# A change to a kernel

A Trainium2 kernel in raw Bass. Each change is traced through the code before it is run; then its result is given, and at the end why.

## The inputs

From the reference program:

~~~python
D_MODEL = 1024
BATCH = 1
SEQ = 1024
DEPTH = 1
DEC_BATCH = 8
DEC_SEQ = 1
PAST_LEN = 256
PAGE_SIZE = 128
HEAD_DIM = 64
DIL_PAIRS = ((128, 1), (512, 4), (2048, 16))
N_DIL = 3
H_G = D_MODEL // 256
N_A_HEADS = N_DIL * H_G
H_B = D_MODEL // 128
A_W = N_A_HEADS * HEAD_DIM
B_W = H_B * HEAD_DIM
N_IN = 3 * A_W + 3 * B_W + 2 * D_MODEL
BLK = 128
Q_BLK = 128
ALIBI_MAX = 8.0
SB_BIAS_INIT = -6.0
N_GROUPS = 4
E_PER = 8
N_EXPERTS = N_GROUPS * E_PER
TOP_K = 2
D_EXPERT = D_MODEL // 2
PLE_DIM = 256
EPS = 1e-6
kernel_name = 'dilated_stickbreak_hmoe_decoder_step'
_drawn_inputs = setup_inputs
def setup_inputs(seed: int = 0) -> dict:
    key = jax.random.key(seed)
    ks = iter(jax.random.split(key, 40))
    nrm = lambda shape, scale: jax.random.normal(next(ks), shape, jnp.float32) * scale
    gain = lambda shape: 1.0 + nrm(shape, 0.02)
    n_pages = PAST_LEN // PAGE_SIZE
    used = DEC_BATCH * n_pages
    n_pool = used + max(1, used // 4)
    page_table = jax.random.permutation(next(ks), n_pool)[:used].reshape(DEC_BATCH, n_pages).astype(jnp.int32)
    return {
        'x_prompt': nrm((BATCH, SEQ, D_MODEL), 1.0),
        'x_sample': nrm((DEC_BATCH, DEC_SEQ, D_MODEL), 1.0),
        'cache_win1': nrm((DEPTH, DEC_BATCH, min(DIL_PAIRS[0][0], PAST_LEN), 2, H_G, HEAD_DIM), 1.0),
        'cache_win2': nrm((DEPTH, DEC_BATCH, min(DIL_PAIRS[1][0], PAST_LEN), 2, H_G, HEAD_DIM), 1.0),
        'cache_win3': nrm((DEPTH, DEC_BATCH, min(DIL_PAIRS[2][0], PAST_LEN), 2, H_G, HEAD_DIM), 1.0),
        'cache_sb': nrm((DEPTH, n_pool, PAGE_SIZE, 2, H_B, HEAD_DIM), 1.0),
        'page_table': page_table,
        'p_prompt': nrm((DEPTH, BATCH, SEQ, PLE_DIM), 1.0),
        'p_sample': nrm((DEPTH, DEC_BATCH, DEC_SEQ, PLE_DIM), 1.0),
        'g_mix': gain((DEPTH, D_MODEL)),
        'w_in': nrm((DEPTH, D_MODEL, N_IN), D_MODEL ** -0.5),
        'w_oa': nrm((DEPTH, H_G * HEAD_DIM, D_MODEL), (H_G * HEAD_DIM) ** -0.5),
        'w_ob': nrm((DEPTH, B_W, D_MODEL), B_W ** -0.5),
        'b_sb': SB_BIAS_INIT + nrm((DEPTH, H_B), 0.5),
        'w_out': nrm((DEPTH, D_MODEL, D_MODEL), D_MODEL ** -0.5),
        'g_moe': gain((DEPTH, D_MODEL)),
        'w_rg': nrm((DEPTH, D_MODEL, N_GROUPS), D_MODEL ** -0.5),
        'b_rg': nrm((DEPTH, N_GROUPS), 0.01),
        'w_re': nrm((DEPTH, D_MODEL, N_GROUPS * E_PER), D_MODEL ** -0.5),
        'b_re': nrm((DEPTH, N_GROUPS * E_PER), 0.01),
        'w_up': nrm((DEPTH, N_EXPERTS, D_MODEL, D_EXPERT), D_MODEL ** -0.5),
        'w_gate': nrm((DEPTH, N_EXPERTS, D_MODEL, D_EXPERT), D_MODEL ** -0.5),
        'w_down': nrm((DEPTH, N_EXPERTS, D_EXPERT, D_MODEL), D_EXPERT ** -0.5),
        'g_ple': gain((DEPTH, D_MODEL)),
        'w_pg': nrm((DEPTH, D_MODEL, D_MODEL), D_MODEL ** -0.5),
        'w_pp': nrm((DEPTH, PLE_DIM, D_MODEL), PLE_DIM ** -0.5),
        'g_final': gain((D_MODEL,)),
    }
def setup_inputs(seed=0):
    import zlib
    import numpy as np
    out = dict(_drawn_inputs(seed))
    spreads = {}
    factors = {'g_mix': 2.838,
     'b_sb': 2.972,
     'b_rg': 24.183,
     'b_re': 13.815,
     'g_ple': 59.159,
     'g_final': 7.838,
     'cache_sb': 8.0,
     'g_moe': 3.97}
    for name, (base, spread) in spreads.items():
        noise = np.random.default_rng([zlib.crc32(name.encode()), seed]).standard_normal(out[name].shape)
        drawn = base * np.exp(spread * noise) if base else spread * noise
        out[name] = __import__('jax').numpy.asarray(drawn.astype(out[name].dtype))
    for name, factor in factors.items():
        out[name] = (out[name] * factor).astype(out[name].dtype)
    return out
~~~

## The kernel

This version passes the check below. Parts that the changes do not touch are left out, as marked.

~~~python
from contextlib import ExitStack
import concourse.bass as bass
from concourse import mybir
F32 = mybir.dt.float32
F32R = mybir.dt.float32r
I32 = mybir.dt.int32
ALU = mybir.AluOpType
ACT = mybir.ActivationFunctionType
AX = mybir.AxisListType.X
P = 128
D = 1024
KD = D // P
SEQ = 1024
DEC = 8
NT = SEQ + DEC
QT = SEQ // P
# ... lines 17 to 19 left out
DIL = ((128, 1), (512, 4), (2048, 16))
A_W = N_DIL * H_G * HD
B_W = H_B * HD
# ... lines 23 to 25 left out
CA, CB = A_W // P, B_W // P
NSPLIT = 3
NS = NT // NSPLIT
# ... lines 29 to 37 left out
ASG = 2 * NT
# ... lines 39 to 47 left out
def need(eng, sem, value):
    if not isinstance(value, int) or value > 0:
        eng.wait_ge(sem, value)
def looped(eng, n, step):
    step(0)
    with eng.Fori(1, n) as it:
        step(it)
# ... lines 55 to 59 left out
def rows(t):
    return P if t < QT else DEC
def products(pe, out, w_high, w_low, m_high, m_low, first, last):
    pe.matmul(out, w_low, m_high, start=first, stop=False)
    pe.matmul(out, w_high, m_low, start=False, stop=False)
    return pe.matmul(out, w_high, m_high, start=False, stop=last)
def norm_in(nc, g, x_of):
    ctx = ExitStack()
    with ctx:
        sb = lambda n, s, d=F32: ctx.enter_context(nc.sbuf_tensor(n, s, d))
        sem = lambda n: ctx.enter_context(nc.semaphore(n))
# ... lines 71 to 78 left out
        tp = [ctx.enter_context(nc.psum_tensor(f"n_tp{j}", [P, KD, P], F32)) for j in range(2)]
        x_in = [sem(f"n_x_in{j}") for j in range(R)]
        gm_in, ssq, mean, root, inv, scaled, turned, stored = map(sem, (
# ... lines 82 to 84 left out
        def _(sp):
            with nc.allow_non_contiguous_dma(reason="1024 gains, once"):
                sp.dma_start(gm[:, :], g["g_mix"].rearrange("a (k p) -> p (a k)", p=P)).then_inc(gm_in, 16)
            for t in range(TT):
                if t >= R:
                    sp.wait_ge(scaled, t - R + 1)
                sp.dma_start(xt[0:rows(t), t % R, :], x_of(t)).then_inc(x_in[t % R], 16)
        @block.scalar
        def _(act):
            for t in range(TT):
                r = rows(t)
# ... lines 96 to 103 left out
        def _(dve):
            dve.wait_ge(gm_in, 16)
            for t in range(TT + 1):
                if t < TT:
                    r = rows(t)
                    dve.wait_ge(ssq, t + 1)
                    dve.tensor_scalar(rt[0:r, t:t + 1], ss[0:r, t:t + 1], 1.0 / D, EPS, ALU.mult,
                                      ALU.add).then_inc(mean, 1)
                    dve.wait_ge(root, t + 1)
                    dve.reciprocal(rstd[0:r, t:t + 1], rt[0:r, t:t + 1]).then_inc(inv, 1)
                    dve.wait_ge(inv, t + 1)
                    if t >= 2:
                        dve.wait_ge(turned, t - 1)
                    dve.tensor_scalar(xn[0:r, t % 2, :], xt[0:r, t % R, :], rstd[0:r, t:t + 1], None,
                                      ALU.mult).then_inc(scaled, 1)
                if t >= 1:
                    u = t - 1
                    r = rows(u)
                    dve.wait_ge(turned, u + 1)
                    dve.tensor_tensor(g["u"][:, :, u * P:u * P + r], tp[u % 2][:, :, 0:r],
                                      gm[:, :].unsqueeze(2).to_broadcast([P, KD, r]),
                                      ALU.mult).then_inc(stored, 1)
        @block.tensor
        def _(pe):
            pe.wait_ge(g["ident_set"], 2)
            for t in range(TT):
                r = rows(t)
                pe.wait_ge(scaled, t + 1)
                if t >= 2:
                    pe.wait_ge(stored, t - 1)
                for k in range(KD):
                    last = pe.transpose(tp[t % 2][:, k, 0:r], xn[0:r, t % 2, k * P:(k + 1) * P],
                                        g["ident"][0:r, 0:r])
                last.then_inc(turned, 1)
        @block.gpsimd
        def _(pool):
            pool.memset(g["ident"][:, :], 0.0).then_inc(g["ident_set"], 1)
            pool.wait_ge(g["ident_set"], 1)
            pool.affine_select(out=g["ident"][:, :], in_=g["ident"][:, :], compare_op=ALU.not_equal, fill=1.0,
                               base=0, pattern=[[-1, P]], channel_multiplier=1).then_inc(g["ident_set"], 1)
def project(nc, g):
    ctx = ExitStack()
    with ctx:
        sb = lambda n, s, d=F32: ctx.enter_context(nc.sbuf_tensor(n, s, d))
        sem = lambda n: ctx.enter_context(nc.semaphore(n))
        w = sb("p_w", [P, 2, KD, P])
        wh = sb("p_wh", [P, 2, KD, P], F32R)
        wl = sb("p_wl", [P, 2, KD, P], F32R)
        zc = sb("p_zc", [P, 2, NT])
# ... lines 153 to 209 stand in the diff
                act.wait_ge(w_in[b], it * 16 + 16)
                need(act, acc_full, (it - 1) * 2 * NSPLIT + (b + 1) * NSPLIT)
                act.activation(wh[:, b, :, :], w[:, b, :, :], ACT.Copy).then_inc(wh_full, 1)
            cut(0, 0)
# ... lines 214 to 270 stand in the diff
    def unit(it, j, lag):
        p_, x = (it, j - lag) if j >= lag else (it - 1, j - lag + size)
        return p_, x // QT, x % QT, it * size + (j - lag)
    def there(it, j, lag):
        return not isinstance(it, int) or 0 <= it * size + j - lag < n * size
    def passes(eng, step, lag):
        for j in range(size):
            step(0, j)
        with eng.Fori(1, n) as it:
            for j in range(size):
                step(it, j)
        for j in range(lag):
            step(n, j)
    return unit, passes, there
def window_rows(g):
    ztok = g["ztok"]
    GW = H_G * HD
    jobs = [(f"win{x + 1}", min(DIL[x][0], SEQ), A_W + x * GW, 2 * A_W + x * GW, GW) for x in range(N_DIL)]
    jobs.append(("sb", SEQ, 3 * A_W + B_W, 3 * A_W + 2 * B_W, B_W))
    moves = []
    for name, m, kc, vc, width in jobs:
        for group, lo, hi in (("prompt", SEQ - m, SEQ), ("sample", SEQ, NT)):
            dst = g["out_" + name + "_" + group]
            for x, c in enumerate((kc, vc)):
                moves.append((dst[:, x, :], ztok[lo:hi, c:c + width]))
    return moves
def stick_and_gates(nc, g, c0):
    ctx = ExitStack()
    with ctx:
        sb = lambda n, s, d=F32: ctx.enter_context(nc.sbuf_tensor(n, s, d))
        sem = lambda n: ctx.enter_context(nc.semaphore(n))
        ps = lambda n, s: ctx.enter_context(nc.psum_tensor(n, s, F32))
        ORDER = (7, 0, 6, 1, 5, 2, 4, 3)
        PAIRS = H_B // 2
        STEPS = PAIRS * QT
        U = 2 * STEPS
        ZB, WB, HALF = 7, 3, 512
        FOLD, EXP, SCAN, RISE, TURN, VALUES, EVICT = 1, 2, 3, 4, 5, 6, 7
        LAST = U + EVICT
        CH = 2 * KD - c0
        M = KD * 3
        CHUNK = M * NSPLIT
        q = (g["opening"]["q"], g["opening"]["q1"])
# ... lines 314 to 317 left out
        z = sb("s_z", [P, ZB, SEQ])
        w = sb("s_w", [P, WB, SEQ])
        r = (g["opening"]["r0"], sb("s_r", [P, SEQ]))
        aT = sb("s_aT", [P, 2, SEQ])
# ... lines 322 to 325 left out
        S = ps("s_S", [P, 2, HALF])
        tp = [ps(f"s_tp{j}", [P, 512]) for j in range(2)]
        O = [ps(f"s_O{j}", [P, 512]) for j in range(2)]
        acc = [ps(f"s_g_acc{j}", [P, 512]) for j in range(2)]
        const, kept = sem("s_const"), sem("s_kept")
        s_full, z_full, masked, r_full, w_full, e_full, t_full, cum_full, al_full, a_full = map(sem, (
            "s_s_full", "s_z_full", "s_masked", "s_r_full", "s_w_full", "s_e_full", "s_t_full",
            "s_cum_full", "s_al_full", "s_a_full"))
        tp_full, tp_read, o_full, o_read = map(sem, ("s_tp_full", "s_tp_read", "s_o_full", "s_o_read"))
# ... lines 335 to 337 left out
        gwh_full, gwl_full, acc_full, gate_full = map(sem, ("s_wh_full", "s_wl_full", "s_acc_full", "s_gate_full"))
        ident, zT, ztok, obT, uh, ul, gT = (g[n] for n in ("ident", "zT", "ztok", "obT", "uh", "ul", "gT"))
        CQ, CK, COLV = 3 * CA, 3 * CA + CB, 3 * A_W + 2 * B_W
        ztv = ztok[0:SEQ, :].rearrange("(t p) n -> p t n", p=P)
        win_v = g["w_in"].rearrange("a (k p) n -> p (a k) n", p=P)
# ... lines 343 to 357 left out
        first, count, n_tp = {}, {}, 0
        for s in range(LAST + 1):
            if live(s, TURN):
                u = s - TURN
                first[u], count[u] = n_tp, len(turn_groups(unit(u)[2] + 1))
# ... lines 363 to 370 left out
        evict_at = [min(done_at((n + 1) * M) + (n >= 8), LAST) for n in range(CH * NSPLIT)]
# ... lines 372 to 374 left out
        def _(sp):
            def load(p_):
                b = p_ % 2
                need(sp, o_full, (p_ - 1) * QT)
                sp.dma_start(q[b][:, :], zT[CQ + p_, :, 0:SEQ]).then_inc(qkv_in[b], 16)
                sp.dma_start(k[b][:, :], zT[CK + p_, :, 0:SEQ]).then_inc(qkv_in[b], 16)
                sp.dma_start(v[b][:, :, :], ztv[:, :, COLV + p_ * P:COLV + (p_ + 1) * P]).then_inc(qkv_in[b], 16)
                sp.dma_start(bias[b][:, :], g["b_sb"][:, 2 * p_:2 * p_ + 2].broadcast_to([P, 2])).then_inc(qkv_in[b], 16)
            def load_gate(c):
                need(sp, gwl_full, c)
                sp.dma_start(gw[:, :, :], win_v[:, :, QKV + (c0 + c) * P:QKV + (c0 + c + 1) * P]).then_inc(gw_in, 16)
            load(1)
# ... lines 387 to 389 left out
            for s in range(LAST + 1):
                if s >= 3 and rows_out:
                    dst, src = rows_out.pop(0)
                    sp.dma_start(dst, src).then_inc(kept, 16)
# ... lines 394 to 396 left out
                if s >= VALUES and (s - VALUES) % (2 * QT) == 0 and 1 <= (s - VALUES) // (2 * QT) < PAIRS - 1:
                    load((s - VALUES) // (2 * QT) + 1)
                for c in range(CH):
                    if evict_at[c * NSPLIT + NSPLIT - 1] == s:
                        sp.wait_ge(gate_full, (c + 1) * NSPLIT)
# ... lines 402 to 404 left out
            sp.wait_ge(kept, n_kept)
        @block.tensor
        def _(pe):
# ... lines 408 to 417 left out
            def turn(u):
                pe.wait_ge(a_full, u + 1)
                for n, (t0, m) in enumerate(turn_groups(unit(u)[2] + 1)):
                    need(pe, tp_read, first[u] + n - 1)
                    for t in range(m):
                        last = pe.transpose(tp[(first[u] + n) % 2][:, t * P:(t + 1) * P],
                                            z[:, u % ZB, (t0 + t) * P:(t0 + t + 1) * P], ident[:, :])
                    last.then_inc(tp_full, 1)
            def values(st):
                p_, i = st // QT, ORDER[st % QT]
                u = 2 * st + 1
                pe.wait_ge(tp_read, first[u] + count[u])
# ... lines 430 to 436 left out
            def gates(m0, m1):
                for m in range(m0, m1):
                    grp, x = divmod(m, M)
                    c, s = divmod(grp, NSPLIT)
# ... lines 441 to 447 left out
                    last = pe.matmul(acc[grp % 2][:, 0:NS], lhs[:, c % 2, kk, :], rhs[:, kk, t], start=(x == 0),
                                     stop=(x == M - 1), skip_group_check=True)
                    if x == M - 1:
                        last.then_inc(acc_full, 1)
            for s in range(LAST + 1):
# ... lines 453 to 458 left out
                if live(s, TURN):
                    turn(s - TURN)
# ... lines 461 to 463 left out
        def _(act):
            act.preload_act_table_set("natural_log_exp_and_others")
            def cut(c):
                act.wait_ge(gw_in, 16 * (c + 1))
                need(act, acc_full, (c - 1) * NSPLIT)
                act.activation(gwh[:, c % 2, :, :], gw[:, :, :], ACT.Copy).then_inc(gwh_full, 1)
            def evict(grp):
                c, s = divmod(grp, NSPLIT)
                if s == 0:
                    need(act, g_out[c % 2], 16 * (c // 2))
                act.wait_ge(acc_full, grp + 1)
                act.activation(gate[:, c % 2, s * NS:(s + 1) * NS], acc[grp % 2][:, 0:NS], ACT.Copy).then_inc(gate_full, 1)
            for s in range(LAST + 1):
# ... lines 477 to 484 left out
                if s < U and piece(s // 2, s % 2) > 0:
                    st, c = divmod(s, 2)
                    n = piece(st, c)
                    for b in range(2):
                        u = 2 * st + b
                        act.wait_ge(s_full, z_first[st, c] + b + 1)
                        if c == 0 and u >= ZB:
                            act.wait_ge(tp_full, first[u - ZB] + count[u - ZB])
# ... lines 493 to 506 left out
                for grp in range(CH * NSPLIT):
# ... lines 508 to 517 left out
        def _(dve):
# ... lines 519 to 522 left out
            for s in range(LAST + 1):
# ... lines 524 to 556 left out
                if live(s, TURN):
                    u = s - TURN
                    need(dve, o_full, u // 2)
                    for n, (t0, m) in enumerate(turn_groups(unit(u)[2] + 1)):
                        dve.wait_ge(tp_full, first[u] + n + 1)
                        dve.tensor_copy(aT[:, u % 2, t0 * P:(t0 + m) * P],
                                        tp[(first[u] + n) % 2][:, 0:m * P]).then_inc(tp_read, 1)
def dilated(nc, g):
    ctx = ExitStack()
    with ctx:
        sb = lambda n, s, d=F32: ctx.enter_context(nc.sbuf_tensor("d_" + n, s, d))
        sem = lambda n: ctx.enter_context(nc.semaphore("d_" + n))
        ps = lambda n, s: ctx.enter_context(nc.psum_tensor("d_" + n, s, F32))
        PAIRS = H_G // 2
        STRIDE = DIL[1][1]
        UNITS = 2 * QT
        TOTAL = PAIRS * UNITS
# ... lines 574 to 600 left out
        at = lambda lag: {score_step(a) + lag: a for a in range(TOTAL)}
# ... lines 602 to 616 left out
        acc = sb("acc", [P, PAIRS, SEQ])
# ... lines 618 to 629 left out
        S = [[ps(f"S{n}{b}", [P, 512]) for b in range(2)] for n in range(2)]
        tp = [ps(f"tp{b}", [P, 512]) for b in range(2)]
# ... lines 632 to 636 left out
        drawn, kept, bias_step, bias_set = map(sem, ("drawn", "kept", "bias_step", "bias_set"))
        s_full, row_full, joint_step, nm_full, p_full, tp_full, o_full, oa_read, ob_read, fin = map(sem, (
            "s_full", "row_full", "joint_step", "nm_full", "p_full", "tp_full", "o_full", "oa_read",
            "ob_read", "fin"))
        nat_full, nat_kept, far_full, sum_full, total_step, inv_full, inv_kept = map(sem, (
# ... lines 642 to 649 left out
        ident, zT, ztok, oaT = g["ident"], g["zT"], g["ztok"], g["oaT"]
# ... lines 651 to 658 left out
        def load_qk(eng, p_, x):
            c = x * PAIRS + p_
            eng.dma_start(q[:, p_, x, :], zT[c, :, 0:SEQ]).then_inc(qk_in[p_][x], 16)
            eng.dma_start(k[:, p_, x, :], zT[CA + c, :, 0:SEQ]).then_inc(qk_in[p_][x], 16)
# ... lines 663 to 674 left out
        def _(sp):
# ... lines 676 to 681 left out
            def classes_out(p_, src, at, dst, out_sem, in_sem):
                for b in range(2):
                    sp.dma_start(classes(p_, at)[:, b, :, :], by_class(src, p_)[:, b, :, :]).then_inc(out_sem, 16)
                sp.wait_ge(out_sem, 32)
                sp.dma_start(dst, natural(p_, at)).then_inc(in_sem, 16)
            for x in range(N_DIL):
                load_qk(sp, 0, x)
            with nc.allow_non_contiguous_dma(reason="maxima and sums in another order"):
# ... lines 690 to 693 left out
                for p_ in range(PAIRS):
# ... lines 695 to 699 left out
                    for b in range(2):
                        sp.dma_start(inv[b * HD:(b + 1) * HD, p_, :],
                                     maxes[p_, 3, b, :].unsqueeze(0).broadcast_to([HD, SEQ])).then_inc(n_in[p_][1], 16)
        @block.gpsimd
        def _(pool):
            pool.iota(dist[:, :], pattern=[[-1, BAND]], base=P, channel_multiplier=1).then_inc(drawn, 1)
            pool.wait_ge(bias_step, 3)
            for x in range(N_DIL):
                pool.affine_select(out=md[:, x, :], in_=md[:, x, :], compare_op=ALU.is_ge, fill=NEG, base=P,
                                   pattern=[[-1, BAND]], channel_multiplier=1).then_inc(kept, 1)
            for x in range(2):
                pool.wait_ge(kept, x + 1)
                pool.affine_select(out=md[:, x, :], in_=md[:, x, :], compare_op=ALU.is_ge, fill=NEG,
                                   base=REACH[x] - P, pattern=[[1, BAND]], channel_multiplier=-1).then_inc(kept, 1)
        @block.tensor
        def _(pe):
# ... lines 716 to 729 left out
            def turn(a):
                p_, u = place(a)
                for b in range(2):
                    pe.wait_ge(p_full, 2 * a + b + 1)
                    need(pe, pT_full[b], a)
                    for t in range(width(u) // P):
                        c = START[u] + t * P
                        last = pe.transpose(tp[b][:, t * P:(t + 1) * P], row[:, b, c:c + P], ident[:, :])
                    last.then_inc(tp_full, 1)
# ... lines 739 to 773 left out
            def natural_rows(p_):
                pe.wait_ge(row_full, 2 * (p_ * UNITS + QT))
                pe.transpose(nat_ps, mst[:, p_, 0, :, :], ident[:, :]).then_inc(nat_full, 1)
            def far_maxima(p_):
                pe.wait_ge(m_in[p_][1], 16)
                pe.transpose(far_ps, mrows[:, p_, 1, :], ident[0:ROWS, 0:ROWS]).then_inc(far_full, 1)
            def far_sums(p_):
                pe.wait_ge(n_in[p_][0], 16)
                pe.transpose(sum_ps, drows[:, p_, 0, :], ident[0:ROWS, 0:ROWS]).then_inc(sum_full, 1)
            def inverse_rows(p_):
                pe.wait_ge(total_step, 2 * (p_ + 1))
                pe.transpose(inv_ps, total[:, p_, :, :], ident[:, :]).then_inc(inv_full, 1)
# ... lines 786 to 805 left out
        def _(act):
# ... lines 807 to 811 left out
            for s in range(LAST):
                if s in at_evict and place(at_evict[s])[1] < QT:
# ... lines 814 to 816 left out
                    act.activation(acc[:, p_, queries(u)], O[a % 2][:, 0:P], ACT.Copy).then_inc(oa_read, 1)
                if s in at_turn:
# ... lines 819 to 821 left out
                    act.wait_ge(tp_full, 2 * a + 2)
                    act.activation(pT[:, a % 2, 1, 0:n], tp[1][:, 0:n], ACT.Copy).then_inc(pT_full[1], 1)
# ... lines 824 to 832 left out
        def _(dve):
# ... lines 834 to 844 left out
            dve.wait_ge(kept, 5)
# ... lines 846 to 850 left out
            for s in range(LAST):
# ... lines 852 to 861 left out
                if s in at_turn:
# ... lines 863 to 865 left out
                    dve.wait_ge(tp_full, 2 * a + 1)
                    dve.tensor_copy(pT[:, a % 2, 0, 0:n], tp[0][:, 0:n]).then_inc(pT_full[0], 1)
                if s in at_score:
                    a = at_score[s]
                    p_, u = place(a)
                    for b in range(2):
                        dve.wait_ge(s_full, 2 * a + b + 1)
                        if p_:
                            dve.wait_ge(tp_full, 2 * (a - UNITS) + b + 1)
# ... lines 875 to 906 left out
                if s in at_done:
# ... lines 908 to 910 left out
                    dve.tensor_tensor(oaT[:, p_, 0:SEQ], acc[:, p_, :], inv[:, p_, :], ALU.mult).then_inc(fin, 1)
def decode_and_gates(nc, g, chunks):
    ctx = ExitStack()
    with ctx:
        sb = lambda n, s, d=F32: ctx.enter_context(nc.sbuf_tensor(n, s, d))
        sem = lambda n: ctx.enter_context(nc.semaphore(n))
        ps = lambda n, s: ctx.enter_context(nc.psum_tensor(n, s, F32))
# ... lines 918 to 923 left out
        GROUPS = chunks * NSPLIT
# ... lines 925 to 961 left out
        acc = [ps(f"g_acc{j}", [P, 512]) for j in range(3)]
# ... lines 963 to 968 left out
        cleared, kq_in, v_in, pool_step, bias_set, dve_step, scored, s_full, sT_full, row_full, p_full, pn_full, \
            pT_full, pT_read, oT_full, done = map(sem, (
# ... lines 971 to 973 left out
        table_in, ev_in, eq_in, ebias_in, multiplied, es_full, esT_full, z_full, w_full, t_full, \
            al_full, a_full, aT_full, aT_read, eoT_full = map(sem, (
# ... lines 976 to 978 left out
        ek_in = [sem(f"e_k_in{b}") for b in range(DEC)]
        gw_in = [sem(f"g_w_in{j}") for j in range(2)]
        g_out = [sem(f"g_g_out{j}") for j in range(2)]
        gwh_full, gwl_full, acc_full, gate_full = map(sem, ("g_wh_full", "g_wl_full", "g_acc_full", "g_gate_full"))
        pages = g["cache_sb"].rearrange("a n k c h d -> (a n) k c (h d)")
        n_pool = pages.shape[0]
        ident, ztok, oaT, obT, uh, ul, gT = (g[n] for n in ("ident", "ztok", "oaT", "obT", "uh", "ul", "gT"))
        win_v = g["w_in"].rearrange("a (k p) n -> p (a k) n", p=P)
        tok = ztok[SEQ:NT, :]
        block = ctx.enter_context(nc.Block())
        def cached(eng, dst, cache_at, x, done_sem):
            p0, n, step = ((0, P, 1), (0, N1, DIL[1][1]), (N1, N2, DIL[2][1]))[x]
            c = g[f"cache_win{x + 1}"]
            src = c[0, :, 0:n * step:step, cache_at, :, :].rearrange("b n h d -> n b (h d)")
            eng.dma_start(dst[p0:p0 + n, min(x, 1), :, :], src).then_inc(done_sem, 16)
        def own_row(eng, dst, own_at, x, done_sem):
# ... lines 995 to 997 left out
        def _(sp):
            def query(x):
                p0, n = ((0, P), (0, N1), (N1, N2))[x]
                q = tok[:, x * GW:(x + 1) * GW].unsqueeze(0)
                sp.dma_start(Q[p0:p0 + n, min(x, 1), :, :], q.broadcast_to([n, DEC, GW])).then_inc(kq_in, 16)
            def load_page(dst, b, x, at, done_sem):
# ... lines 1004 to 1034 left out
            sp.wait_ge(es_full, DEC * PG)
            sp.dma_start(o["q"][:, :], g["zT"][3 * CA, :, 0:SEQ]).then_inc(o["qkv_in"][0], 16)
# ... lines 1037 to 1269 left out
def merge(nc, g):
    ctx = ExitStack()
    with ctx:
        sb = lambda n, s, d=F32: ctx.enter_context(nc.sbuf_tensor(n, s, d))
        sem = lambda n: ctx.enter_context(nc.semaphore(n))
        KA, KB = 2, CB
        KO = KA + KB
        PASSES = KD // 2
# ... lines 1278 to 1286 left out
        bank = [[ctx.enter_context(nc.psum_tensor(f"m_{n}{j}", [P, 512], F32)) for n in ("ya", "yb")]
                for j in range(3)]
        w_in = [sem(f"m_w_in{j}") for j in range(2)]
        g_in = [sem(f"m_g_in{j}") for j in range(2)]
        full, wh_full, wl_full, oh_full, ol_full, sig_full, part_full, merged, mh_full, ml_full = map(sem, (
# ... lines 1292 to 1299 left out
        def _(sp):
            def load(it, b):
                f = it * 2 + b
                need(sp, wl_full, (it - 1) * 2 + b + 1)
                for lo, hi, t in ((0, KA, "w_oa"), (KA, KO, "w_ob")):
                    sp.dma_start(w[:, b, lo:hi, :], kp(t)[:, :, bass.ds(f * P, P)]).then_inc(w_in[b], 16)
                need(sp, part_full, ((it - 1) * U + (b + 1) * NSPLIT) * 2)
                for x in range(2):
                    sp.dma_start(gate[:, b, x, :], gT[bass.ds(f + x * KD, 1), :, :]
                                 .rearrange("a p n -> (a p) n")).then_inc(g_in[b], 16)
# ... lines 1310 to 1315 left out
        def _(pe):
            def step(it):
                for b in range(2):
                    pe.wait_ge(wl_full, it * 2 + b + 1)
                    for s in range(NSPLIT):
                        j = b * NSPLIT + s
                        need(pe, part_full, it * (2 * U) + (2 * j - 4))
                        t = slice(s * NS, (s + 1) * NS)
                        for k in range(KO):
                            if isinstance(it, int) and j == 0:
                                pe.wait_ge(ol_full, k + 1)
                            last = products(pe, bank[j % 3][k >= KA][:, 0:NS], wh[:, b, k, :], wl[:, b, k, :],
                                            oh[:, k, t], ol[:, k, t], k in (0, KA), k in (KA - 1, KO - 1))
                        last.then_inc(full, 1)
# ... lines 1330 to 1358 left out
        def _(dve):
# ... lines 1360 to 1367 left out
            def step(it, more=True):
                for b in range(2):
                    dve.wait_ge(sig_full, it * 2 + b + 1)
                    for s in range(NSPLIT):
                        j = b * NSPLIT + s
                        dve.wait_ge(full, it * U + j + 1)
                        need(dve, merged, it * U + (j - 1))
                        for x in range(2):
                            dve.tensor_tensor(part[:, j % 2, x, :], gate[:, b, x, s * NS:(s + 1) * NS],
                                              bank[j % 3][x][:, 0:NS], ALU.mult).then_inc(part_full, 1)
                    if more:
                        cut(it + 1, b)
                    for s in range(NSPLIT):
                        j = b * NSPLIT + s
                        dve.wait_ge(mh_full, it * U + (j + 1))
                        dve.tensor_tensor(place(mTl, it, b, s), summed[:, j, :], place(mTh, it, b, s), ALU.subtract)\
                            .then_inc(ml_full, 1)
# ... lines 1385 to 1387 left out
        def _(pool):
            def step(it):
                for j in range(U):
                    pool.wait_ge(part_full, it * (2 * U) + (2 * j + 2))
                    need(pool, ml_full, (it - 1) * U + (j + 1))
                    pool.tensor_tensor(summed[:, j, :], part[:, j % 2, 0, :], part[:, j % 2, 1, :],
                                       ALU.add).then_inc(merged, 1)
            looped(pool, PASSES, step)
def residual(nc, g, x_of):
    ctx = ExitStack()
    with ctx:
        sb = lambda n, s, d=F32: ctx.enter_context(nc.sbuf_tensor(n, s, d))
        sem = lambda n: ctx.enter_context(nc.semaphore(n))
        ps = lambda n, s: ctx.enter_context(nc.psum_tensor(n, s, F32))
        RING = 4
# ... lines 1403 to 1413 left out
        acc = [ps(f"r_acc{j}", [P, D]) for j in range(2)]
        tp = ps("r_tp", [P, KD, P])
        lg = ps("r_lg", [P, 64])
        w_in = [sem(f"r_w_in{j}") for j in range(RING)]
        wh_full, wl_full = sem("r_wh_full"), sem("r_wl_full")
        x_in = [sem(f"r_x_in{j}") for j in range(2)]
        small_in, acc_full, h_full, ssq, mean, root, inv, u2_full, tp_full, u2T_full, lg_full, lg_read, cleared = \
            map(sem, ("r_small_in", "r_acc_full", "r_h_full", "r_ssq", "r_mean", "r_root", "r_inv", "r_u2_full",
                      "r_tp_full", "r_u2T_full", "r_lg_full", "r_lg_read", "r_cleared"))
        u2, logit, mTh, mTl, ident = g["u2"], g["logit"], g["mTh"], g["mTl"], g["ident"]
# ... lines 1424 to 1527 left out
def route(nc, g):
    ctx = ExitStack()
    with ctx:
        sb = lambda n, s, d=F32: ctx.enter_context(nc.sbuf_tensor("t_" + n, s, d))
        sem = lambda n: ctx.enter_context(nc.semaphore("t_" + n))
# ... lines 1533 to 1536 left out
        el, a32, oh1, oh2, both, pos = (sb(n, T32) for n in ("el", "a32", "oh1", "oh2", "both", "pos"))
# ... lines 1538 to 1718 left out
def experts(nc, g):
    ctx = ExitStack()
    with ctx:
        sb = lambda n, s, d=F32: ctx.enter_context(nc.sbuf_tensor("x_" + n, s, d))
        sem = lambda n: ctx.enter_context(nc.semaphore("x_" + n))
        ps = lambda n, s: ctx.enter_context(nc.psum_tensor("x_" + n, s, F32))
# ... lines 1725 to 1738 left out
        gh_full, uh_full, gl_full, ul_full, x_clear = (g["x_" + n] for n in ("gh_full", "uh_full", "gl_full", "ul_full", "x_clear"))
# ... lines 1740 to 1746 left out
        xs, ys, meta_row, ident, from_token, to_row = (g[n] for n in ("xs", "ys", "meta_row", "ident", "from_token", "to_row"))
# ... lines 1748 to 1768 left out
        def _(sp):
            def step(it, b):
                n = it * 2 + b
                col = n * 4
                e = sp.value_load(meta_row[0:1, bass.ds(col, 1)], min_val=0, max_val=NE - 1)
                w = lambda W: W[bass.ds(e, 1), :, :, :].rearrange("a p k f -> (a p) k f")
                opening = isinstance(it, int) and n == 0
                for dst, src, cut, done in () if opening else ((wg, Wg, gl_full, wg_in), (wu, Wu, ul_full, wu_in)):
                    for half in range(2):
                        need(sp, cut, it * 4 + (2 * b - 1 + half))
                        sp.dma_start(dst[:, HALVES[half], :], w(src)[:, HALVES[half], :]).then_inc(done[half], 16)
                one = lag(it, b, 1)
                if one:
                    load_down(*one)
# ... lines 1783 to 1797 left out
        def _(pe):
            def turn(new, b, it):
                pe.wait_ge(x_in[b], it * 16 + 16)
                by_k = x[:, b, :].rearrange("t (p k) -> t k p", k=KD)
                need(pe, xl_full, new)
                for k in range(KD):
                    last = pe.transpose(tpx[:, k, :], by_k[:, k, :], ident[:, :])
                last.then_inc(tpx_full, 1)
# ... lines 1806 to 1836 left out
            def step(it, j):
                one, two = lag(it, j, 1), lag(it, j, 2)
                if one:
                    gate(one[0])
                if two:
                    turn_hidden(two[0])
                if one:
                    up(one[0])
                turn(it * 2 + j, j, it)
                if two:
                    down(*two)
# ... lines 1848 to 1857 left out
        def _(act):
# ... lines 1859 to 1880 left out
            def step(it, j):
                one, two, three = lag(it, j, 1), lag(it, j, 2), lag(it, j, 3)
                new = it * 2 + j
                if three:
                    output(*three)
                if two:
                    high_down(*two)
                if one:
                    sigmoid(one[0])
                if two:
                    high_hidden(two[0])
                opening = isinstance(it, int) and new == 0
                if not opening:
                    high(new, wg, wgh, wg_in, g_full, gh_full)
                act.wait_ge(tpx_full, new + 1)
                need(act, u_full, new)
                act.activation(xh[:, :, :], tpx[:, :, :], ACT.Copy).then_inc(xh_full, 1)
                if not opening:
                    high(new, wu, wuh, wu_in, u_full, uh_full)
# ... lines 1900 to 1913 left out
        def _(dve):
# ... lines 1915 to 1939 left out
            def step(it, j):
                one, two = lag(it, j, 1), lag(it, j, 2)
                new = it * 2 + j
                if two:
                    low_down(two[0], two[1])
                if one:
                    gated(one[0])
                if two:
                    hidden_T(two[0])
                for half in range(2):
                    low(new, half, wg, wgh, wgl, gh_full, gl_full)
                if one:
                    hidden(one[0])
                low_x(new)
                for half in range(2):
                    low(new, half, wu, wuh, wul, uh_full, ul_full)
# ... lines 1956 to 1969 left out
        def _(pool):
# ... lines 1971 to 1988 left out
            def step(it, j):
                gather(it * 2 + j, j, it)
                four = lag(it, j, 4)
                if four:
                    scatter(*four)
# ... lines 1994 to 1999 left out
def finish(nc, g, p_of, y_of):
    ctx = ExitStack()
    with ctx:
        sb = lambda n, s, d=F32: ctx.enter_context(nc.sbuf_tensor("f_" + n, s, d))
        sem = lambda n: ctx.enter_context(nc.semaphore("f_" + n))
        ps = lambda n, s: ctx.enter_context(nc.psum_tensor("f_" + n, s, F32))
# ... lines 2006 to 2022 left out
        tp = ps("tp", [P, KD, P])
# ... lines 2024 to 2035 left out
        wt, ys, ident = (g[n] for n in ("wt", "ys", "ident"))
# ... lines 2037 to 2229 left out
def build(nc, g):
    ctx = ExitStack()
    with ctx:
        def dram(n, s, d=F32):
            return nc.dram_tensor(n, s, d, kind="Internal").ap()
        def sb(n, s, d=F32):
            return ctx.enter_context(nc.sbuf_tensor(n, s, d))
        weights = ExitStack()
        def held(n, s, d=F32):
            return weights.enter_context(nc.sbuf_tensor(n, s, d))
# ... lines 2240 to 2242 left out
        g["gT"] = nc.dram_tensor("gT", (2 * KD, P, NT), F32, kind="Internal").ap()
        g["xs"] = nc.dram_tensor("xs", (NT, D), F32, kind="Internal").ap()
        g["ys"] = nc.dram_tensor("ys", (ASG, D), F32, kind="Internal").ap()
# ... lines 2246 to 2248 left out
        g["ident"] = sb("ident", [P, P])
# ... lines 2250 to 2252 left out
        opening = {"qkv_in": [ctx.enter_context(nc.semaphore(f"s_qkv_in{j}")) for j in range(2)],
                   "gw_in": ctx.enter_context(nc.semaphore("s_g_w_in"))}
# ... lines 2255 to 2265 left out
        uh = nc.sbuf_tensor("uh", [P, KD, NT], F32R, side="right")
        g["uh"] = uh.__enter__()
        ul = nc.sbuf_tensor("ul", [P, KD, NT], F32R, side="right")
        g["ul"] = ul.__enter__()
        with nc.sbuf_tensor("u2", [P, TT, D], F32) as u2:
# ... lines 2271 to 2276 left out
            first = nc.free_semaphores[0]
# ... lines 2278 to 2301 left out
            for n in ("wg_in", "wu_in"):
                g["x_" + n] = [ctx.enter_context(nc.semaphore(f"x_{n}{j}")) for j in range(2)]
            for n in ("gh_full", "uh_full", "gl_full", "ul_full", "x_clear"):
                g["x_" + n] = ctx.enter_context(nc.semaphore("x_" + n))
# ... lines 2306 to 2335 left out
~~~

## The check

Each version is built for the chip and then run in the instruction-level simulator with its race detector on. The run must end, and the outputs must be finite and agree with the reference within bounds. A version can fail by a data race, a semaphore race, a deadlock, NaN or inf, wrong values, a read of memory that it has not written, or a refusal by the build. The simulator fills memory that was never written with NaN and refuses most reads of bytes that still belong to an earlier tile.

## Change 1, to the kernel above

~~~diff
--- before.py
+++ after.py
@@ -153,57 +153,77 @@
         zk = sb("p_zk", [P, 2, TT, P])
         acc = [ctx.enter_context(nc.psum_tensor(f"p_acc{j}", [P, 512], F32)) for j in range(6)]
         tp = [ctx.enter_context(nc.psum_tensor(f"p_tp{j}", [P, 4, P], F32)) for j in range(2)]
+        tail = [acc[(1 - b) * NSPLIT][0:DEC, 0:P] for b in range(2)]
         w_in = [sem(f"p_w_in{j}") for j in range(2)]
         z_out = [sem(f"p_z_out{j}") for j in range(2)]
         k_out = g["pool_dma"][0:2]
-        acc_full, zc_full, tp_full, zk_full, wh_full, wl_full, uh_full, ul_full = map(sem, (
-            "p_acc_full", "p_zc_full", "p_tp_full", "p_zk_full", "p_wh_full", "p_wl_full", "p_uh_full", "p_ul_full"))
+        acc_full, zc_full, tail_full, tail_read, tp_full, zk_full, wh_full, wl_full, uh_full, ul_full = map(sem, (
+            "p_acc_full", "p_zc_full", "p_tail_full", "p_tail_read", "p_tp_full", "p_zk_full", "p_wh_full", "p_wl_full",
+            "p_uh_full", "p_ul_full"))
         u, uh, ul, ident, zT, ztok = g["u"], g["uh"], g["ul"], g["ident"], g["zT"], g["ztok"]
         win_v = g["w_in"].rearrange("a (k p) n -> p (a k) n", p=P)
         zt_v = ztok[0:SEQ, :].rearrange("(t p) n -> p t n", p=P)
         block = ctx.enter_context(nc.Block())
         PASSES = CHUNKS // 2
-        GROUPS = [(0, 4), (4, 4), (8, 1)]
-        NG_ = len(GROUPS)
+        KEPT = CA + CB
+        GROUPS = [(0, 4), (4, 4)]
+        RUNS = [(0, CA, CA, True), (CA, KEPT, 3 * CA + CB - 2 * CA, True),
+                (KEPT, KEPT + CA // 2, -2 * KEPT, False),
+                (KEPT + CA // 2, PASSES, 3 * CA - 2 * (KEPT + CA // 2), False)]
+        def each_pass(eng, step):
+            for lo, hi, shift, kept in RUNS:
+                step(lo, shift, kept)
+                inner = hi - (hi == PASSES)
+                if inner > lo + 1:
+                    with eng.Fori(lo + 1, inner) as it:
+                        step(it, shift, kept)
+                if hi == PASSES:
+                    step(PASSES - 1, shift, kept)
+        def first(it):
+            return isinstance(it, int) and it == 0
+        def final(it):
+            return isinstance(it, int) and it == PASSES - 1
+        def kept_before(it):
+            return isinstance(it, int) and it <= KEPT
         @block.sync
         def _(sp):
-            def load(it, b):
-                sp.dma_start(w[:, b, :, :], win_v[:, :, bass.ds((it * 2 + b) * P, P)]).then_inc(w_in[b], 16)
-            load(0, 0)
-            load(0, 1)
-            with sp.Fori(0, PASSES - 1) as it:
+            def step(it, shift, kept):
                 for b in range(2):
-                    sp.wait_ge(wl_full, it * 2 + b + 1)
-                    load(it + 1, b)
+                    need(sp, wl_full, it * 2 + (b - 1))
+                    sp.dma_start(w[:, b, :, :], win_v[:, :, bass.ds((it * 2 + (b + shift)) * P, P)]).then_inc(w_in[b], 16)
+            each_pass(sp, step)
         @block.tensor
         def _(pe):
-            def turn(it, b):
+            def turn(it, b, kept):
                 pe.wait_ge(zc_full, it * 2 * NSPLIT + (b + 1) * NSPLIT)
-                for n, (t0, m) in enumerate(GROUPS):
-                    j = b * NG_ + n
-                    need(pe, zk_full, it * 2 * NG_ + (j - 1))
+                for n, (t0, m) in enumerate(GROUPS if kept else ()):
+                    need(pe, zk_full, it * 4 + (2 * b + n - 1))
                     for t in range(t0, t0 + m):
-                        last = pe.transpose(tp[j % 2][0:rows(t), t - t0, :],
-                                            zc[:, b, t * P:t * P + rows(t)], ident[:, :])
+                        last = pe.transpose(tp[n][:, t - t0, :], zc[:, b, t * P:(t + 1) * P], ident[:, :])
                     last.then_inc(tp_full, 1)
-            def step(it):
+                need(pe, tail_read, it * 2 + (b - 1))
+                if not (final(it) and b == 1):
+                    pe.wait_ge(zc_full, it * 2 * NSPLIT + (b + 1) * NSPLIT + 1)
+                pe.transpose(tail[b], zc[:, b, SEQ:NT], ident[:, :]).then_inc(tail_full, 1)
+            def step(it, shift, kept):
                 for b in range(2):
                     need(pe, zc_full, (it - 1) * 2 * NSPLIT + (b + 1) * NSPLIT)
-                    pe.wait_ge(wl_full, it * 2 + b + 1)
+                    need(pe, tail_read, it * 2 + (b - 2))
+                    pe.wait_ge(wl_full, it * 2 + (b + 1))
                     for s in range(NSPLIT):
                         t = slice(s * NS, (s + 1) * NS)
                         for k in range(KD):
-                            if isinstance(it, int) and b == 0 and s == 0:
+                            if first(it) and b == 0 and s == 0:
                                 pe.wait_ge(ul_full, k + 1)
                             last = products(pe, acc[b * NSPLIT + s][:, 0:NS], wh[:, b, k, :], wl[:, b, k, :],
                                             uh[:, k, t], ul[:, k, t], k == 0, k == KD - 1)
                         last.then_inc(acc_full, 1)
                     if b == 1:
-                        turn(it, 0)
-                    elif not isinstance(it, int):
-                        turn(it - 1, 1)
-            looped(pe, PASSES, step)
-            turn(PASSES - 1, 1)
+                        turn(it, 0, kept)
+                    elif not first(it):
+                        turn(it - 1, 1, kept or kept_before(it))
+            each_pass(pe, step)
+            turn(PASSES - 1, 1, False)
         @block.scalar
         def _(act):
             def cut(it, b):
@@ -214,57 +234,60 @@
             for k in range(KD):
                 act.activation(uh[:, k, :], u[:, k, :], ACT.Copy).then_inc(uh_full, 1)
             cut(0, 1)
-            def step(it, more=True):
+            def step(it, shift, kept):
                 for b in range(2):
-                    need(act, tp_full, it * 2 * NG_ + (b - 1) * NG_)
+                    need(act, tail_full, it * 2 + (b - 1))
                     need(act, z_out[b], it * 16)
                     for s in range(NSPLIT):
-                        act.wait_ge(acc_full, it * 2 * NSPLIT + b * NSPLIT + s + 1)
+                        act.wait_ge(acc_full, it * 2 * NSPLIT + (b * NSPLIT + s + 1))
                         act.activation(zc[:, b, s * NS:(s + 1) * NS], acc[b * NSPLIT + s][:, 0:NS],
                                        ACT.Copy).then_inc(zc_full, 1)
-                    if more:
+                    if not final(it):
                         cut(it + 1, b)
                 for b in range(2):
                     act.wait_ge(zc_full, it * 2 * NSPLIT + (b + 1) * NSPLIT)
-                    act.dma_start(zT[bass.ds(it * 2 + b, 1), :, :].rearrange("a p n -> (a p) n"),
+                    act.dma_start(zT[bass.ds(it * 2 + (b + shift), 1), :, :].rearrange("a p n -> (a p) n"),
                                   zc[:, b, :]).then_inc(z_out[b], 16)
-            looped(act, PASSES - 1, step)
-            step(PASSES - 1, more=False)
+            each_pass(act, step)
             for b in range(2):
                 act.wait_ge(z_out[b], PASSES * 16)
         @block.vector
         def _(dve):
             def cut(it, b):
-                dve.wait_ge(wh_full, it * 2 + b + 1)
+                dve.wait_ge(wh_full, it * 2 + (b + 1))
                 dve.tensor_tensor(wl[:, b, :, :], w[:, b, :, :], wh[:, b, :, :], ALU.subtract).then_inc(wl_full, 1)
             cut(0, 0)
             for k in range(KD):
                 dve.wait_ge(uh_full, k + 1)
                 dve.tensor_tensor(ul[:, k, :], u[:, k, :], uh[:, k, :], ALU.subtract).then_inc(ul_full, 1)
             cut(0, 1)
-            def step(it, more=True):
+            def step(it, shift, kept):
                 for b in range(2):
-                    if more:
+                    if not final(it):
                         cut(it + 1, b)
-                    need(dve, k_out[b], it * 32)
-                    for n, (t0, m) in enumerate(GROUPS):
-                        j = b * NG_ + n
-                        dve.wait_ge(tp_full, it * 2 * NG_ + j + 1)
-                        r = rows(t0)
-                        dve.tensor_copy(zk[0:r, b, t0:t0 + m, :], tp[j % 2][0:r, 0:m, :]).then_inc(zk_full, 1)
-            looped(dve, PASSES - 1, step)
-            step(PASSES - 1, more=False)
+                    if kept or kept_before(it):
+                        need(dve, k_out[b], it * 32)
+                    else:
+                        dve.wait_ge(k_out[b], it * 16 + KEPT * 16)
+                    for n, (t0, m) in enumerate(GROUPS if kept else ()):
+                        dve.wait_ge(tp_full, it * 4 + (2 * b + n + 1))
+                        dve.tensor_copy(zk[:, b, t0:t0 + m, :], tp[n][:, :, :]).then_inc(zk_full, 1)
+                    dve.wait_ge(tail_full, it * 2 + (b + 1))
+                    dve.tensor_copy(zk[0:DEC, b, QT, :], tail[b]).then_inc(tail_read, 1)
+            each_pass(dve, step)
         @block.gpsimd
         def _(pool):
-            def step(it):
+            def step(it, shift, kept):
                 for b in range(2):
-                    c = it * 2 + b
-                    pool.wait_ge(zk_full, it * 2 * NG_ + (b + 1) * NG_)
-                    pool.dma_start(zt_v[:, :, bass.ds(c * P, P)], zk[:, b, 0:QT, :]).then_inc(k_out[b], 16)
-                    pool.dma_start(ztok[SEQ:NT, bass.ds(c * P, P)], zk[0:DEC, b, QT, :]).then_inc(k_out[b], 16)
-            looped(pool, PASSES, step)
+                    at = bass.ds((it * 2 + (b + shift)) * P, P)
+                    if kept:
+                        pool.wait_ge(zk_full, it * 4 + 2 * (b + 1))
+                        pool.dma_start(zt_v[:, :, at], zk[:, b, 0:QT, :]).then_inc(k_out[b], 16)
+                    pool.wait_ge(tail_read, it * 2 + (b + 1))
+                    pool.dma_start(ztok[SEQ:NT, at], zk[0:DEC, b, QT, :]).then_inc(k_out[b], 16)
+            each_pass(pool, step)
             for b in range(2):
-                pool.wait_ge(k_out[b], PASSES * 32)
+                pool.wait_ge(k_out[b], (PASSES + KEPT) * 16)
 def turn_groups(n):
     return [(a, min(4, n - a)) for a in range(0, n, 4)]
 def pipeline(n, size):
~~~

### Trace

1. Hunks in order.
- Set-up: `tail` views `acc[3]` and `acc[0]`; semaphores `tail_full` and `tail_read` are new; `GROUPS` loses its 8-row group; `RUNS`, `each_pass`, `first`, `final` and `kept_before` are new.
- sync: loads `w[:, b]` in a permuted chunk order, waiting on `wl_full`.
- tensor: full transposes only when `kept`; 8-row transposes go into `tail[b]`.
- scalar: `zc` reuse waits on `tail_full`; `zT` rows are permuted.
- vector: `k_out` waits are split; the tail is copied to `zk[0:DEC, b, QT]`.
- gpsimd: the prompt DMA is conditional; final waits change.

2. Chunk map. `CA` = 768/128 = 6 and `CB` = 512/128 = 4. The six projections hold 30 chunks: qA 0–5, kA 6–11, vA 12–17, qB 18–21, kB 22–25, vB 26–29. `CHUNKS` is not printed; 30 gives `PASSES` = 15, which fits `RUNS`.
- Passes 0–5, shift 6: chunks 6–17.
- Passes 6–9, shift 18+4-12 = 10: chunks 22–29.
- Passes 10–12, shift -20: chunks 0–5.
- Passes 13–14, shift 18-26 = -8: chunks 18–21.

Each chunk appears once, and `kept` covers exactly k and v.

3. `each_pass` trips: step(0), Fori(1,6); step(6), Fori(7,10); step(10), Fori(11,13); step(13), then `inner` = 14 is not above 14, so no loop; step(14). All 15 passes run once. Register chunks stay non-negative: pass 11 gives 22-20 = 2. `final` and `first` are false for register passes, correctly, since passes 0 and 14 are always Python integers.

4. Loads. `need(sp, wl_full, it * 2 + (b - 1))`: pass 0 gives -1 and 0, skipped; pass 1 gives 1 and 2; pass 14, b=1 gives 28. Buffer b's last cut was number (it-1)*2+b+1, the same value. DVE's cut waits for `wh_full`, so both readers of `w` are finished.

5. Is `tail` safe inside the accumulators? `tail[0]` is `acc[3]` and `tail[1]` is `acc[0]`.
- turn(0,0) follows the b=1 matmuls of pass 0. It waits for `zc_full` 3, then 4. The fourth increment is ACT's eviction of `acc[3]`, so writer and reader are ordered.
- turn(0,1) runs in step(1) after the b=0 matmuls refill `acc[0]`. It waits for 6, then 7, the eviction of `acc[0]` in pass 1.
- turn(14,0) waits for 84+4 = 88.
- turn(14,1) waits for 90, the last eviction, and needs no extra one.

The accumulated product is therefore read before the transpose overwrites it.

6. Is the tail read before the next matmul overwrites it? The PE waits for `tail_read` >= `it * 2 + (b - 2)`. For pass 5, b=0, `acc[0]` last held the tail of (3,1), index 7; the wait is 8. For b=1, `acc[3]` held (4,0), index 8; the wait is 9. Both are exact. ACT meanwhile evicts `acc[1]`, `acc[2]`, `acc[4]` or `acc[5]`, which are other banks; the Trainium skill's PSUM page makes the collision unit bank and quadrant. The group's first product has `start=first`, which clears the bits in the bank, so stale tail data are overwritten.

7. `zc` reuse. ACT writes `zc[:, b]` after `need(act, tail_full, it * 2 + (b - 1))`. For pass 5, b=0 it is 9, the tail of (4,0); for b=1 it is 10, the tail of (4,1). That tail transpose follows the eight full transposes on the PE queue, and the TensorE page says matmuls complete in program order, so it covers them. `z_out[b]` covers the DMA reader.

8. `tp` ring. Each kept pass makes four `tp_full` and four `zk_full` increments. For pass 3, b=1, n=1, the group index is 15; `tp[1]` was last used by index 13, and the wait is 12+2+1-1 = 14. DVE waits for 12+4 = 16. At pass 10, `kept` is false but `kept_before(10)` is true, so turn(9,1,True) still makes its two groups. At passes 11–14 it is false. Totals stay 40 on both sides.

9. Does the crossed `tail` create a cycle? Trace pass t.
- DVE in step(t-1) cuts (t,0), and after the tail of (t-1,0) cuts (t,1).
- PE does (t,0) matmuls; ACT evicts `acc[0]`, needing the tail of (t-1,0).
- PE turns (t-1,1), needing that eviction and earlier DVE reads.
- ACT's b=1 needs the tail of (t-1,1), now present, and the (t,1) matmuls, whose `wl` cut came before DVE's wait for the tail of (t-1,1).
- The eviction of `acc[3]` releases turn(t,0), then DVE's first tail read of step t.

DVE's cut(t+1,0) needs ACT's `cut` after the (t,0) evictions, which need nothing later from DVE. For t=0 the absent waits are at or below zero and skipped. At t=14 no further cut is requested, and turn(14,1) comes after the loop. No cycle appears.

10. `k_out`. Through pass 9 each pass adds 32 per b. Pass 10 waits for 320 by `kept_before`; pass 11 waits for 176+160 = 336; pass 14 for 384. The final wait is (15+10)*16 = 400 = 320+80. Could another DMA's increments fill a wait? Pool issues pass `it` only after DVE's writes, which follow the wait, so no later increments exist then, and every wait names the whole issued sum.

11. Pool reads. The prompt DMA waits for `zk_full` at it*4+2(b+1), both groups; the sample DMA waits for `tail_read` at it*2+b+1. DVE may write `zk[0:DEC, b, QT]` while the prompt DMA reads slots 0–7, which are disjoint bytes. The tail copy is PSUM [8,128] to SBUF on DVE, which is legal.

12. Who reads the prompt rows of q in `ztok`, now unwritten? `window_rows` takes only k and v columns; `stick_and_gates` reads v at `COLV` and q, k from `zT`; `dilated` loads q, k from `zT`, though its remaining loads are left out. Decode uses `ztok[SEQ:NT]`, still written for every chunk. `zT` rows are still written for all chunks.

13. `k_out` is `g["pool_dma"][0:2]`, ending at 400 rather than 480. Its other users are left out; no printed line counts from 480.

14. Weighing: the riskiest new access is the transpose into a live accumulator bank. It is closed before by the extra `zc_full` wait and after by `tail_read`. Orders, counts and run boundaries agree. What remains are the unprinted reads of `ztok` and the shared semaphore. The forecast is a pass.

Verdict before the run: it passes the check (chance of passing: 87 in 100).

### Result

The version passed the check. It also gave the right result on a Trainium2 chip.

## Why change 1 passed

A near version failed with a data race:

~~~text
PsumBankConflict: PSUM bank conflict (core 0): DVE READ(p_acc0) and the earlier PE WRITE(p_acc0) both use PSUM bank 0, partitions 0-31, and nothing orders them: the earlier instruction is PE instruction #244 and engine DVE is only synchronized with PE instructions through #225.
Prior Instruction I-615 :  PE Matmult out=[dt.float32@p_acc0_set:[[512, 128], [1, 344]]] in=[dt.float32r@uh_set+6192:[[8256, 128], [1, 344]], dt.float32r@p_wl_set+768:[[2048, 128], [1, 128]]] start_tensor_calc=False stop_tensor_calc=False tile_size=(128, 128) tile_position=(0, 0) 
[cut]
~~~

From that version to this one:

~~~diff
--- before.py
+++ after.py
@@ -154,5 +154,5 @@
         acc = [ctx.enter_context(nc.psum_tensor(f"p_acc{j}", [P, 512], F32)) for j in range(6)]
         tp = [ctx.enter_context(nc.psum_tensor(f"p_tp{j}", [P, 4, P], F32)) for j in range(2)]
-        tail = [acc[b * NSPLIT][0:DEC, 512 - P:512] for b in range(2)]
+        tail = [acc[(1 - b) * NSPLIT][0:DEC, 0:P] for b in range(2)]
         w_in = [sem(f"p_w_in{j}") for j in range(2)]
         z_out = [sem(f"p_z_out{j}") for j in range(2)]
@@ -203,8 +203,11 @@
                     last.then_inc(tp_full, 1)
                 need(pe, tail_read, it * 2 + (b - 1))
+                if not (final(it) and b == 1):
+                    pe.wait_ge(zc_full, it * 2 * NSPLIT + (b + 1) * NSPLIT + 1)
                 pe.transpose(tail[b], zc[:, b, SEQ:NT], ident[:, :]).then_inc(tail_full, 1)
             def step(it, shift, kept):
                 for b in range(2):
                     need(pe, zc_full, (it - 1) * 2 * NSPLIT + (b + 1) * NSPLIT)
+                    need(pe, tail_read, it * 2 + (b - 2))
                     pe.wait_ge(wl_full, it * 2 + (b + 1))
                     for s in range(NSPLIT):
~~~

The easiest place to break is the 8-row transpose into an accumulator bank. Waits on both sides of it keep it right. `pe.wait_ge(zc_full, it * 2 * NSPLIT + (b + 1) * NSPLIT + 1)` holds it until ScalarE has evicted the bank it lands in; `need(pe, tail_read, it * 2 + (b - 2))` holds the next matmuls on that bank until VectorE has copied the tail out.

In the near version `tail[0]` lay in `acc[0]`, and nothing stood between DVE's copy and the next pass's matmuls there. The message names DVE's read of `p_acc0` against a PE matmul. Its offsets `uh_set+6192` = 6*1032 and `p_wl_set+768` = 6*128 give b=0, s=0, k=6. The count likely fits: 72 transposes in `norm_in` (taking `TT` as 9), 144 matmuls of pass 0, then 8+1 transposes give 225, the tail; 19 more give 244, in pass 1. Waiting for the tail covers #225 only.

Crossing the banks puts the next use of `tail[0]` at `acc[3]`, three accumulation groups later. `tail_read` orders them, and so does the `wl_full` wait on the next line, whose cut VectorE now issues after that tail copy. The bank-and-quadrant rule comes from the Trainium skill's PSUM page, the missing order from the message. The near version was not run on a chip.

The trace in hindsight. Steps 5 and 6 decided it: the `zc_full` wait before the tail, and `tail_read` after it, recount exactly (8 and 9 at pass 5).

Step 6 is false at "ACT meanwhile evicts `acc[1]`, `acc[2]`, `acc[4]` or `acc[5]`". While DVE reads tail (t-1,1) in `acc[0]`, the matmuls (t,1) wait only for `tail_read` 2t-1, one short of that read, so ACT may also be evicting `acc[3]`; likewise `acc[0]` beside a tail in `acc[3]`. These are still other banks, so the conclusion stands.

Step 2's 30 chunks rested on an unprinted constant, and steps 12 and 13 on left-out reads of `ztok` and users of `pool_dma`. The pass settles these for the checked run.

To carry over. When a change parks a second result in a live matmul accumulator bank, check both sides: a wait for the earlier contents' eviction before the write, and a wait for the parked result's reader before the next matmul on that bank.
